# A change to a kernel

A Trainium2 kernel in raw Bass. Each change is traced through the code before it is run; then its result is given, and at the end why.

## The inputs

From the reference program:

~~~python
D_MODEL = 1024
BATCH = 1
SEQ = 1024
DEPTH = 1
DEC_BATCH = 8
DEC_SEQ = 4
PAST_LEN = 8192
PAGE_SIZE = 128
SSM_D_INNER = 1536
SSM_HEAD_DIM = 64
SSM_HEADS = SSM_D_INNER // SSM_HEAD_DIM
SSM_GROUPS = 4
SSM_HEADS_PER_GROUP = SSM_HEADS // SSM_GROUPS
SSM_STATE = 128
SSM_CONV = 4
SSM_CHUNK = 128
SSM_CONV_DIM = SSM_D_INNER + 2 * SSM_GROUPS * SSM_STATE
GM_WIDTH = 512
GM_GROUPS = 4
GM_GROUP_DIM = GM_WIDTH // GM_GROUPS
GM_CHUNK = 128
IN_DIM = SSM_D_INNER + SSM_CONV_DIM + SSM_HEADS + 2 * GM_WIDTH
MEM_LEN = 256
MEM_HEADS = 4
MEM_HEAD_DIM = D_MODEL // MEM_HEADS
MOE_GROUPS = 4
MOE_EXPERTS_PER_GROUP = 4
MOE_EXPERTS = MOE_GROUPS * MOE_EXPERTS_PER_GROUP
MOE_TOP_K = 2
MOE_D_FF = 512
MOE_BLOCK = 128
NORM_EPS = 1e-6
kernel_name = 'hybrid_ssd_gmlp_hmoe_decode_step'
~~~

The reference program's inputs, by name, type and shape:

~~~text
x_prompt: float32 [1, 1024, 1024]
x_sample: float32 [8, 4, 1024]
mem_prompt: float32 [1, 256, 1024]
state_ssm: float32 [1, 8, 24, 64, 128]
state_conv: float32 [1, 8, 3, 2560]
cache_mem_k: float32 [1, 8, 256, 4, 256]
cache_mem_v: float32 [1, 8, 256, 4, 256]
norm_mix: float32 [1, 1024]
w_in: float32 [1, 1024, 5144]
conv_w: float32 [1, 4, 2560]
conv_b: float32 [1, 2560]
dt_bias: float32 [1, 24]
a_log: float32 [1, 24]
d_skip: float32 [1, 24]
ssm_norm: float32 [1, 1536]
w_a_proj: float32 [1, 1536, 1024]
gm_ln_g: float32 [1, 512]
gm_ln_b: float32 [1, 512]
gm_ws: float32 [1, 4, 128, 128]
gm_bs: float32 [1, 4, 128]
w_b_proj: float32 [1, 512, 1024]
w_gate: float32 [1, 1024, 2048]
b_gate: float32 [1, 2048]
w_out: float32 [1, 1024, 1024]
norm_mem: float32 [1, 1024]
norm_memkv: float32 [1, 1024]
w_mem_q: float32 [1, 1024, 1024]
w_mem_k: float32 [1, 1024, 1024]
w_mem_v: float32 [1, 1024, 1024]
w_mem_o: float32 [1, 1024, 1024]
norm_ffn: float32 [1, 1024]
w_router_group: float32 [1, 1024, 4]
b_router_group: float32 [1, 4]
w_router_expert: float32 [1, 1024, 16]
b_router_expert: float32 [1, 4, 4]
w_expert_gate: float32 [1, 16, 1024, 512]
w_expert_up: float32 [1, 16, 1024, 512]
w_expert_down: float32 [1, 16, 512, 1024]
norm_final: float32 [1024]
~~~

## The kernel

This version passes the check below. Parts that the changes do not touch are left out, as marked.

~~~python
from contextlib import ExitStack
import numpy as np
import concourse.bass as bass
import concourse.mybir as mybir
from concourse.alu_op_type import AluOpType as ALU
ACT = mybir.ActivationFunctionType
AX = mybir.AxisListType.X
F32 = mybir.dt.float32
I32 = mybir.dt.int32
U32 = mybir.dt.uint32
F32R = mybir.dt.float32r
P = 128
BANK = 512
D = 1024
# ... lines 15 to 19 left out
NT = NC + 1
TP = NT * P
DK = D // P
H, HD, G, R, N = 24, 64, 4, 6, 128
DI = H * HD
GW = R * HD
CONV = 4
CD = DI + 2 * G * N
CF = CD // P
XF = DI // P
GM = 512
GMF = GM // P
ML, MH, MD = 256, 4, 256
MT = ML // P
# ... lines 34 to 40 left out
COL_V = COL_U + GM
# ... lines 42 to 47 left out
    def __init__(self, eng, sem, base=0):
        self.eng, self.sem, self.base, self.n = eng, sem, base, 0
# ... lines 50 to 57 left out
class Prog:
    def __init__(self, nc, d, out, stages):
        self.nc, self.d, self.out, self.stages = nc, d, out, stages
        self.ctx = ExitStack()
        self.names, self.sems, self.n_out = [], [], 0
    def sb(self, name, shape, dt=F32, ctx=None):
        if name in self.names:
            name = f"{name}_{len(self.names)}"
        self.names.append(name)
        return (ctx or self.ctx).enter_context(self.nc.sbuf_tensor(name, list(shape), dt))
    def sb_at(self, name, shape, dt=F32, ctx=None):
        t = self.sb(name, shape, dt, ctx)
        return t, self.nc.sbuf_base - int(np.prod(shape[1:])) * 4
    def alias(self, name, shape, at):
        return self.nc.alloc_sbuf_tensor_at(name, list(shape), F32R, offset=at)
    def alias32(self, name, shape, at):
        return self.nc.alloc_sbuf_tensor_at(name, list(shape), F32, offset=at)
# ... lines 75 to 77 left out
    def sem(self, name):
        s = self.nc.alloc_semaphore(name)
        self.sems.append(s)
        return s
# ... lines 82 to 87 left out
VEC_A = CONV * CF + CF
VEC = {"norm_mix": 0, "norm_mem": 8, "norm_memkv": 16, "norm_ffn": 24, "b_gate": 32, "ssm_norm": 48}
VEC_B = 60
def stage_constants(g, first):
    nc, d = g.nc, g.d
    ps = g.psum
    with ExitStack() as ctx:
# ... lines 95 to 98 left out
        def _(sp):
            first.load(sp)
# ... lines 101 to 123 left out
def stage_norm(g, tag, x, gain, dst, tiles, x_dram=None):
    nc, ps = g.nc, g.psum
    RING = 3
# ... lines 127 to 196 left out
class TurnedIn:
    def __init__(self, g, at):
        self.w = g.alias32("t_w", [P, 2, DK, P], at)
        self.s_w = [g.sem(f"t_w_loaded{i}") for i in range(2)]
        self.w_in = g.d["w_in"][0].rearrange("(k p) n -> p k n", p=P)
    def load(self, sp, q, col):
        sp.dma_start(self.w[:, q], self.w_in[:, :, col]).then_inc(self.s_w[q], 16)
class RowsIn:
    RING = 3
    def __init__(self, g, ctx):
        self.g = g
        self.x, self.gain = g.x_ring, g.gain_row[:]
        self.w, w_at = g.sb_at("r_w", [P, 2, DK, BANK], ctx=ctx)
# ... lines 210 to 220 left out
    def load_vectors(self, sp):
        g = self.g
        for i, (name, n) in enumerate((("conv_w", CONV * CF), ("conv_b", CF))):
            sp.dma_start(self.va[i * CONV * CF:i * CONV * CF + n, :],
# ... lines 225 to 239 left out
    def load(self, sp):
        self.load_x(sp, 0)
        sp.dma_start(self.gain, self.g.flat["norm_mix"].partition_broadcast(P)).then_inc(self.s_gain, 16)
        for p in range(DK // 2):
            sp.dma_start(self.w[:, 0, 2 * p:2 * p + 2, :], self.w_in[:, 2 * p:2 * p + 2, COL_V:COL_V + BANK]
                         ).then_inc(self.s_w0[p], 16)
        for t in range(1, self.RING):
            self.load_x(sp, t)
def stage_rows(g, first):
# ... lines 249 to 251 left out
    RING = first.RING
    NZ = DI // BANK
    TA, TB = 6, 3
    with ExitStack() as ctx:
# ... lines 256 to 274 left out
        s_w = [g.sem(f"r_w_loaded{i}") for i in range(2)]
# ... lines 276 to 295 left out
        PW, VB = 4, 5
# ... lines 297 to 310 left out
        def _(sp):
# ... lines 312 to 314 left out
            sp.dma_start(w[:, 1], w_in[:, :, first_col[1]:first_col[1] + BANK]).then_inc(s_w[1], 16)
# ... lines 316 to 325 left out
            for j in range(2, NZ + 1):
                sp.wait_ge(s_wl, PW * (j - 1))
                sp.wait_ge(s_mm, (j - 1) * NT)
                sp.dma_start(w[:, j % 2], w_in[:, :, first_col[j]:first_col[j] + BANK]).then_inc(s_w[j % 2], 16)
            sp.wait_ge(s_wl, PW * NZ)
            sp.wait_ge(s_mm, NZ * NT)
            for q in range(2):
                first.turned.load(sp, q, slice(COL_XBC + q * P, COL_XBC + (q + 1) * P))
# ... lines 334 to 342 left out
        def _(pe):
# ... lines 344 to 356 left out
            def turn_state():
                pe.wait_ge(s_ve, 1)
                for f in range(CF):
# ... lines 360 to 432 left out
        def _(act):
# ... lines 434 to 457 left out
            def w_high(j):
                if j:
                    act.wait_ge(s_w[j % 2], 16 * ((j + 1) // 2))
# ... lines 461 to 534 left out
        def _(dve):
# ... lines 536 to 566 left out
            for c in range(2, NT):
# ... lines 568 to 580 left out
                if c == 4:
                    dve.wait_ge(s_stt, 1)
                    nc.vector.tensor_copy(g.cst[:].rearrange("p f r -> p (f r)"), ps[:, VB, 0:CF * 3 * NB]).then_inc(s_ve, 1)
# ... lines 584 to 613 left out
                return P if c < NC else NS
            for c in range(NT):
                n = rows(c)
                if c == NC:
                    dve.wait_ge(s_vs, 16 * QC)
                nc.vector.bn_stats(st[0:n, c, :], g.v[0:n, c, :]).then_inc(s_v, 1)
                dve.wait_ge(s_v, c + 1)
                nc.vector.bn_aggr(mv[0:n, c, :], st[0:n, c, :]).then_inc(s_vm, 1)
            dve.wait_ge(s_vr, 1)
            vc = Chain(dve, s_v, NT)
            for c in range(NT):
                n = rows(c)
                v = g.v[0:n, c, :]
                vc.done(nc.vector.tensor_scalar(v, v, mv[0:n, c, 0:1], rs[0:n, c:c + 1], ALU.subtract, ALU.mult))
                vc.done(nc.vector.tensor_tensor(v, v, g.lng[0:n], ALU.mult))
                nc.vector.tensor_tensor(v, v, g.lnb[0:n], ALU.add).then_inc(s_vo, 1)
        @block.gpsimd
        def _(pool):
            for t in range(NT):
                pool.wait_ge(s_sq, t + 1)
                nc.gpsimd.tensor_scalar(xs[:, t:t + 1], xs[:, t:t + 1], 1.0 / D, EPS, ALU.mult, ALU.add).then_inc(s_ms, 1)
                pool.wait_ge(s_ms, t + 1)
                nc.gpsimd.tensor_tensor(xs[:, t:t + 1], xs[:, t:t + 1], g.mhalf[:, 0:1], ALU.pow).then_inc(s_xr, 1)
                if t == NC - 2:
                    pool.wait_ge(s_tr, NC - RING + 1)
                    nc.gpsimd.memset(x[:, NC % RING, :], 0.0).then_inc(s_xz, 1)
            pool.wait_ge(s_vm, NT)
            nc.gpsimd.tensor_scalar(rs[:], mv[:, :, 1], 1.0, EPS, ALU.mult, ALU.add).then_inc(s_vm, 1)
            pool.wait_ge(s_vm, NT + 1)
            nc.gpsimd.tensor_tensor(rs[:], rs[:], g.mhalf[:, 0:NT], ALU.pow).then_inc(s_vr, 1)
CB_S = CONV - 1 + SEQ
CB_B = CONV - 1 + LS
CB_W = CB_S + NB * CB_B
CB_OUT = CB_W - (CONV - 1)
def stage_turned(g, first):
    nc, ps = g.nc, g.psum
    hh, hl = g.hT_high, g.hT_low
    WT, GB = 6, 7
    with ExitStack() as ctx:
        w, s_w = first.w, first.s_w
        wh = g.sb("t_w_high", [P, 2, DK, P], F32R, ctx=ctx)
        wl = g.sb("t_w_low", [P, 2, DK, P], F32R, ctx=ctx)
        cb = g.sb("t_conv_in", [P, 2, CB_W], ctx=ctx)
        ca = g.sb("t_conv_out", [P, 2, CB_W], ctx=ctx)
        wr = g.sb("g_w_rows", [P, G, P], ctx=ctx)
        wT = g.sb("g_wT", [P, G, P], ctx=ctx)
        ws = g.sb("g_w_sample", [NS, G, NS], ctx=ctx)
        sg = g.sb("g_sums", [P, G, T], ctx=ctx)
        s_gw, s_gws, s_gz, s_gt, s_gT, s_gm, s_gb, s_gu = (g.sem("g_" + n) for n in (
            "w_loaded", "ws_loaded", "zeroed", "w_turned", "w_ready", "product", "biased", "gated"))
        s_mm = g.sem("t_product")
        s_wh, s_wl = g.sem("t_w_high_ready"), g.sem("t_w_low_ready")
        s_pf = g.sem("t_psum_free")
        s_z = g.sem("t_zeroed")
        s_in = g.sem("t_conv_in_ready")
        s_st = g.sem("t_state_in")
        s_c = g.sem("t_conv_chain")
        s_co = g.sem("t_conv_done")
# ... lines 672 to 677 stand in the diff
        def sample_view(ap, lo, n):
            return ap[:, CB_S:CB_S + NB * CB_B].rearrange("p (b j) -> p b j", j=CB_B)[:, :, lo:lo + n]
        @block.sync
        def _(sp):
            sp.dma_start(wr[:], g.d["gm_ws"][0].rearrange("g t s -> t g s")).then_inc(s_gw, 16)
            def pair(i):
                for q in range(2):
                    sp.wait_ge(s_wl, i * 2 + q + 1)
                    first.load(sp, q, bass.ds(i * 2 * P + COL_XBC + q * P, P))
            for i in range(1, 4):
                pair(i)
            sp.wait_ge(s_gz, 1)
            with nc.allow_non_contiguous_dma(reason="4 x 4 corners"):
                for b in range(NB):
                    for gg in range(G):
                        src = g.d["gm_ws"][0, gg, 0:LS, 0:LS].rearrange("t s -> s t")
                        sp.dma_start(ws[LS * b:LS * b + LS, gg, LS * b:LS * b + LS], src).then_inc(s_gws, 16)
            with sp.Fori(4, CF // 2) as i:
                pair(i)
# ... lines 697 to 705 stand in the diff
            def tile(f):
                q = f % 2
                pe.wait_ge(s_wl, f + 3)
                pe.wait_ge(s_pf, f + 1)
                for n in range(3):
                    x = slice(n * SLAB, (n + 1) * SLAB)
                    for k in range(DK):
                        mm = matmul3(nc, ps[:, 3 * q + n, 0:SLAB], wh[:, q, k, :], wl[:, q, k, :],
                                     hh[:, k, x], hl[:, k, x], k == 0, k == DK - 1)
                mm.then_inc(s_mm, 1)
            def gating(c):
                if c:
                    pe.wait_ge(s_gb, c)
                for gg in range(G):
                    if c < NC:
                        mm = nc.tensor.matmul(ps[:, GB, gg * P:(gg + 1) * P], g.v[:, c, gg * P:(gg + 1) * P],
                                              wT[:, gg, :], start=True, stop=True)
                    else:
                        mm = nc.tensor.matmul(ps[:, GB, gg * NS:(gg + 1) * NS], g.v[0:NS, c, gg * P:(gg + 1) * P],
                                              ws[:, gg, :], start=True, stop=True)
                mm.then_inc(s_gm, 1)
            def lasts(r):
                if r:
                    pe.wait_ge(s_le, r)
                for k in range(8 if r < 2 else 4):
                    f = 8 * r + k
                    tr = nc.tensor.transpose(ps[0:27, 6 + k // 4, (k % 4) * P:(k % 4 + 1) * P],
                                             g.lasts[:, f, :], g.ident[:])
                tr.then_inc(s_lt, 1)
            tile(0)
            pe.wait_ge(s_gw, 16)
            for gg in range(G):
                tr = nc.tensor.transpose(ps[:, WT, gg * P:(gg + 1) * P], wr[:, gg, :], g.ident[:])
            tr.then_inc(s_gt, 1)
            tile(1)
            for c in range(NC):
                tile(2 * c + 2)
                tile(2 * c + 3)
                if c == 0:
                    pe.wait_ge(s_gT, 1)
                gating(c)
            tile(CF - 2)
            pe.wait_ge(s_gT, 2)
            gating(NC)
            tile(CF - 1)
            tile(CF)
            pe.wait_ge(s_gb, NT)
            pe.wait_ge(s_ls, CF + 2)
            for r in range(3):
                lasts(r)
                tile(CF + r + 1)
        @block.scalar
        def _(act):
            act.sem_inc(s_pf, 2)
            def high(f, n, q):
                act.wait_ge(s_w[q], n * 16)
                nc.scalar.activation(wh[:, q], w[:, q], ACT.Copy).then_inc(s_wh, 1)
# ... lines 763 to 765 left out
            with act.Fori(0, CF // 2) as i:
# ... lines 767 to 777 left out
                for q in range(2):
# ... lines 779 to 783 left out
                    act.dma_start(g.x_scr[:, :, i * 2 + q, :].rearrange("c p t -> p c t"),
                                  ca[:, q, 0:SEQ].rearrange("p (c t) -> p c t", t=P)).then_inc(s_sto[q], 16)
            for f in range(GMF):
                act.wait_ge(s_mm, CF + f + 1)
# ... lines 788 to 790 left out
                if f + 2 < GMF:
                    high(CF + f + 2, (CF + f + 2) // 2 + 1, f % 2)
            for q in range(2):
                act.wait_ge(s_sto[q], 16 * (CF // 2))
        @block.vector
        def _(dve):
            nc.vector.memset(cb[:, :, 0:CONV - 1], 0.0).then_inc(s_z, 1)
            dve.sem_inc(s_co, 2)
            dve.sem_inc(s_wl, 2)
            def gating(c, dst):
                dve.wait_ge(s_gm, c + 1)
                nc.vector.tensor_tensor(dst, ps[:, GB, :].rearrange("p (g t) -> p g t", t=P), g.bs[:], ALU.add).then_inc(s_gb, 1)
# ... lines 803 to 807 left out
            def conv(i):
                for q in range(2):
# ... lines 810 to 814 left out
                    dve.wait_ge(s_sto[q], i * 16)
                    wk = [g.veca[:, bass.ds(f + j * CF, 1)] for j in range(CONV + 1)]
                    ch = Chain(dve, s_c, i * 6 + 3 * q)
                    ch.done(nc.vector.tensor_scalar(o, c[:, 0:CB_OUT], wk[0], wk[CONV], ALU.mult, ALU.add))
                    for j in range(1, CONV):
                        op = nc.vector.scalar_tensor_tensor(o, c[:, j:j + CB_OUT], wk[j], o, ALU.mult, ALU.add)
                        if j < CONV - 1:
                            ch.done(op)
                    op.then_inc(s_co, 1)
                    low(f + 2, q)
            conv(0)
            dve.wait_ge(s_gt, 1)
            nc.vector.tensor_tensor(wT[:], ps[:, WT, :].rearrange("p (g t) -> p g t", t=P), mid(g.tri[:], G),
                                    ALU.mult).then_inc(s_gT, 1)
            with dve.Fori(1, NC + 1) as i:
                conv(i)
                gating(i - 1, sg[:, :, bass.ds(i * P - P, P)])
            dve.wait_ge(s_gws, 16 * NB * G)
            nc.vector.tensor_tensor(ws[:], ws[:], mid(g.btri[:], G), ALU.mult).then_inc(s_gT, 1)
            conv(CF // 2 - 1)
            dve.wait_ge(s_gm, NT)
            for gg in range(G):
                op = nc.vector.tensor_tensor(sg[:, gg, SEQ:T].rearrange("p (b j) -> p b j", j=LS),
                                             ps[:, GB, gg * NS:(gg + 1) * NS].rearrange("p (b j) -> p b j", j=LS),
                                             mid(g.bs[:, gg, 0:LS], NB), ALU.add)
            op.then_inc(s_gb, 1)
            dve.wait_ge(s_gb, NT)
            for r in range(GMF):
                dve.wait_ge(s_pf, CF + r + 3)
                nc.vector.tensor_tensor(g.uT[:, r, :], g.uT[:, r, :], sg[:, r, :], ALU.mult).then_inc(s_gu, 1)
                if r + 2 < GMF:
                    low(CF + r + 2, r % 2)
                if r < 3:
                    dve.wait_ge(s_lt, r + 1)
                    n = 8 if r < 2 else 4
                    nc.vector.tensor_copy(g.lrow[:, 8 * r * P:(8 * r + n) * P],
                                          ps[0:27, 6:6 + n // 4, :].rearrange("p b t -> p (b t)")).then_inc(s_le, 1)
        @block.gpsimd
        def _(pool):
            nc.gpsimd.memset(ws[:], 0.0).then_inc(s_gz, 1)
            pool.sem_inc(s_ls, 2)
            with pool.Fori(0, CF // 2) as i:
                for q in range(2):
                    f = i * 2 + q
                    pool.wait_ge(s_co, f + 1)
                    nc.gpsimd.tensor_copy(sample_view(cb[:, q, :], 0, CONV - 1),
                                          g.cst[:, f, :].rearrange("p (b j) -> p b j", j=CONV - 1)).then_inc(s_st, 1)
                    pool.wait_ge(s_pf, f + 3)
                    nc.gpsimd.tensor_copy(g.lasts[:, f, 0:CONV - 1], cb[:, q, SEQ:SEQ + CONV - 1])
                    nc.gpsimd.tensor_copy(g.lasts[:, f, CONV - 1:27].rearrange("p (b j) -> p b j", j=CONV - 1),
                                          sample_view(cb[:, q, :], LS, CONV - 1)).then_inc(s_ls, 1)
def stage_ssd(g):
    nc, ps = g.nc, g.psum
    hh, hl = g.hT_high, g.hT_low
    w_gate = g.d["w_gate"][0].rearrange("(k p) n -> p k n", p=P)
    XW = R * HD
    TR, YO, RB, YD, ST, GB = 0, 1, 2, 4, 5, 6
    gain = VEC["ssm_norm"]
    STEPS = NC * G
    GT = 2 * DK
    DR = 2 + 2 * R
# ... lines 876 to 881 stand in the diff
        xrb = g.sb("s_xrow", [P, 2, XW + P], ctx=ctx)
        xdt = g.sb("s_xdt", [P, 2, XW], ctx=ctx)
        xdd = g.sb("s_xdd", [P, 2, XW], ctx=ctx)
        xsk = g.sb("s_xskip", [P, 2, XW], ctx=ctx)
        cbm = g.sb("s_cb", [P, 2, P], ctx=ctx)
        att = g.sb("s_att", [P, 2, R, P], ctx=ctx)
        y = g.sb("s_y", [P, 2, XW], ctx=ctx)
        yz = g.sb("s_yz", [P, G, XW], ctx=ctx)
        yn = g.sb("s_yn", [P, 2, XW], ctx=ctx)
        yst = g.sb("s_yT", [P, 2, 3, P], ctx=ctx)
        junk = g.sb("s_junk", [P, XW], ctx=ctx)
# ... lines 893 to 899 stand in the diff
        s_in = [g.sem(f"s_xbc_loaded{i}") for i in range(G)]
        s_zin = [g.sem(f"s_z_loaded{i}") for i in range(G)]
        s_dl = [g.sem(f"s_sums_loaded{i}") for i in range(2)]
        s_yst = [g.sem(f"s_y_stored{i}") for i in range(2)]
        s_tx, s_yo, s_rb, s_yd, s_st, s_yt = (g.sem("s_" + x) for x in (
            "x_turned", "cb_and_yoff", "differences", "ydiag", "new_state", "y_turned"))
        s_xr, s_e, s_ss, s_yn, s_ye = (g.sem("s_" + x) for x in (
            "x_rows", "exp", "squares", "y_normed", "yT_written"))
        s_dc, s_mn, s_cbm, s_att, s_y1, s_y2, s_h = (g.sem("s_" + x) for x in (
            "sums_patterns", "differences_clamped", "cb_masked", "att", "y1", "y2", "h_updated"))
        s_xdd, s_hd, s_y3, s_yz, s_ms, s_rs = (g.sem("s_" + x) for x in (
            "xdd", "h_decayed", "y3", "yz", "mean", "rstd"))
        s_ht, s_ho = g.sem("s_h_turned"), g.sem("s_h_rows_ready")
        s_w = [g.sem(f"s_w_loaded{i}") for i in range(2)]
        s_wh, s_wl = g.sem("s_w_high_ready"), g.sem("s_w_low_ready")
        s_gm, s_ge = g.sem("s_gate_product"), g.sem("s_gate_read")
        s_go = g.sem("s_gate_waited")
        s_gst = [g.sem(f"s_gate_stored{i}") for i in range(2)]
        block = ctx.enter_context(nc.Block("ssd"))
        def before(c, gg, k, first, do):
            if gg >= k:
                do(c, gg - k)
            elif not first:
                do(c - 1, gg - k + G)
        def after(k, m, do):
            n = STEPS + m - k
            if n < STEPS:
                do(n // G, n % G)
        def chunks(eng, body):
            body(0, True, False)
            with eng.Fori(1, NC - 1) as c:
                body(c, False, False)
            body(NC - 1, False, True)
        def slabs(gg):
            return (0, 1) if gg == 0 else (2,) if gg == 1 else (3, 4) if gg == 2 else (5,)
        @block.sync
        def _(sp):
            def load(c, gg):
                x = g.x_scr[c].rearrange("p f t -> p f t")
                sp.dma_start(xin[:, gg, 0:3, :], x[:, 3 * gg:3 * gg + 3, :]).then_inc(s_in[gg], 16)
                sp.dma_start(xin[:, gg, 3:5, :], x[:, XF + gg:CF:G, :]).then_inc(s_in[gg], 16)
            def load_z(c, gg):
                sp.dma_start(zin[:, gg, :], g.z_scr[c][:, gg * XW:(gg + 1) * XW]).then_inc(s_zin[gg], 16)
            def load_sums(c, gg):
                q, hs, ts = gg % 2, slice(R * gg, R * gg + R), bass.ds(c * P, P)
                sp.dma_start(dec[0:2, q, 0:DW_].bitcast(F32).rearrange("s (r t) -> s r t", t=P), g.acs_scr[0:2, hs, ts]).then_inc(s_dl[q], 16)
                for i in range(2):
                    sp.dma_start(dec[2 + R * i:2 + R * i + R, q, DW_:DW_ + P].bitcast(F32), g.acs_scr[2 + i, hs, ts]).then_inc(s_dl[q], 16)
            def store_y(c, gg):
                n, q = c * 4 + gg, gg % 2
                sp.wait_ge(s_ye, n + 1 + 4)
                sp.dma_start(g.y_scr[3 * gg:3 * gg + 3, :, bass.ds(c * P, P)].rearrange("f p t -> p f t"),
                             yst[:, q]).then_inc(s_yst[q], 16)
            def load_w(i, q):
                sp.dma_start(w[:, q], w_gate[:, :, bass.ds(i * P, P)]).then_inc(s_w[q], 16)
            def body(c, first, last_):
                for gg in range(G):
                    n = c * 4 + gg
                    sp.wait_ge(s_rb, n + 1)
                    if gg < 2:
                        load_sums(c, gg + 2)
                    elif not last_:
                        load_sums(c + 1, gg - 2)
                    if not last_:
                        sp.wait_ge(s_yo, n + 1)
                        load(c + 1, gg)
                    def next_z(cc, g2):
                        sp.wait_ge(s_yz, cc * 4 + g2 + 1)
                        load_z(cc + 1, g2)
                    if not (last_ and gg >= 2):
                        before(c, gg, 2, first, next_z)
                    before(c, gg, 4, first, store_y)
                    if gg % 2 and not last_:
                        i = 2 * c + gg // 2
# ... lines 974 to 985 stand in the diff
                store_y(NC - 1, gg)
            sp.wait_ge(s_ho, 1)
            sp.dma_start(g.out["ssm_p"], ho).then_inc(g.s_out, g.stored())
            for q in range(2):
                sp.wait_ge(s_yst[q], 16 * (STEPS // 2))
            sp.wait_ge(g.s_out, 16 * g.n_out)
        @block.tensor
        def _(pe):
            pe.wait_ge(s_dc, 1)
            def front(c, gg):
                n, q = c * 4 + gg, gg % 2
                xb = xin[:, gg]
                pe.wait_ge(s_in[gg], c * 32 + 32)
                pe.wait_ge(s_xr, n)
                pe.wait_ge(s_ye, n)
                for j in range(4):
                    tr = nc.tensor.transpose(ps[:, TR, j * P:(j + 1) * P], xb[:, j, :], g.ident[:])
                tr.then_inc(s_tx, 1)
                pe.wait_ge(s_y1, n)
                pe.wait_ge(s_h, n + 1)
                nc.tensor.matmul(ps[:, YO, XW:XW + P], xb[:, 3, :], xb[:, 4, :], start=True, stop=True)
                nc.tensor.matmul(ps[:, YO, 0:XW], xb[:, 4, :], h[:, gg, :], start=True, stop=True).then_inc(s_yo, 1)
                pe.wait_ge(s_dl[q], c * 96 + (gg // 2) * 48 + 48)
                pe.wait_ge(s_mn, n)
                for j in range(2):
                    mm = nc.tensor.matmul(ps[:, RB + j, 0:XW], dec[:, q, DW_:DW_ + P], dec[:, q, j * XW:(j + 1) * XW],
                                          start=True, stop=True)
                mm.then_inc(s_rb, 1)
            def turn(c, gg):
                n, q = c * 4 + gg, gg % 2
                pe.wait_ge(s_yn, n + G + 1)
                pe.wait_ge(s_ye, n + 4)
                pe.wait_ge(s_xr, min(n + 5, STEPS) if isinstance(c, int) else n + 5)
                for j in range(3):
                    tr = nc.tensor.transpose(ps[:, TR, j * P:(j + 1) * P], yn[:, q, j * P:(j + 1) * P], g.ident[:])
                tr.then_inc(s_yt, 1)
            def back(c, gg):
                n, q = c * 4 + gg, gg % 2
                pe.wait_ge(s_att, n + 1)
                pe.wait_ge(s_y2, n)
                for r in range(R):
                    mm = nc.tensor.matmul(ps[:, YD, r * HD:(r + 1) * HD], att[:, q, r, :],
                                          xdt[:, q, r * HD:(r + 1) * HD], start=True, stop=True)
                mm.then_inc(s_yd, 1)
                pe.wait_ge(s_xdd, n + 1)
                pe.wait_ge(s_h, n + G)
                nc.tensor.matmul(ps[:, ST, 0:XW], xrb[:, q, XW:XW + P], xdd[:, q, :], start=True,
                                 stop=True).then_inc(s_st, 1)
            def gate(c, s):
                q, n = s // 3, s % 3
                if n == 0:
                    pe.wait_ge(s_wl, c * 2 + q + 1)
                pe.wait_ge(s_ge, c * 6 + s + 1)
                x = slice(n * SLAB, (n + 1) * SLAB)
                for k in range(DK):
                    mm = matmul3(nc, ps[:, GB + s % 2, 0:SLAB], wh[:, q, k, :], wl[:, q, k, :],
                                 hh[:, k, x], hl[:, k, x], k == 0, k == DK - 1)
# ... lines 1043 to 1061 left out
            for j in range(XF):
# ... lines 1063 to 1066 left out
        def _(act):
            act.sem_inc(s_st, 2)
            act.sem_inc(s_yd, 2)
            act.sem_inc(s_yn, G)
            act.sem_inc(s_ye, 4)
            act.sem_inc(s_ge, 2)
            def high(i, q, n):
                act.wait_ge(s_w[q], n * 16)
# ... lines 1075 to 1106 left out
            def read(c, s):
# ... lines 1108 to 1112 left out
                act.sem_inc(s_go, 1)
# ... lines 1114 to 1236 left out
def stage_ssd_sample(g, merge):
# ... lines 1238 to 1240 left out
    RING, OUTS, PT = 5, 3, 3
# ... lines 1242 to 1245 left out
    E0, D0, M0, S0, K0 = 0, XF * NB, XF * NB + H, XF * NB + H + NB, XF * NB + H + NB + R
    with ExitStack() as ctx:
        hnew = g.alias32("q_h_new", [P, OUTS, NB, N], g.big_at)
        bm_at = g.big_at + OUTS * NB * N * 4
        bm = g.alias("q_b_masked", [P, NB, G * N], bm_at)
        hT = g.alias32("q_hT", [P, 2, NB, XW], bm_at + NB * G * N * 4)
        h0 = g.alias32("q_h0", [P, RING, NB, N], bm_at + (NB * G * N + 2 * NB * XW) * 4)
# ... lines 1253 to 1262 left out
        et = g.sb("q_etot", [P, XF, NB], ctx=ctx)
# ... lines 1264 to 1288 left out
        def _(sp):
            def load(u):
                sp.dma_start(h0[:, u % RING], h_in[u]).then_inc(s_h0[u % RING], 16)
            for u in range(RING):
                load(u)
            for gg in range(G):
                sp.dma_start(zin[gg * NS:(gg + 1) * NS, :], g.z_scr[c][0:NS, gg * XW:(gg + 1) * XW]).then_inc(s_z, 16)
            for q in range(2):
                merge.load(sp, 0, q)
            for u in range(XF):
                sp.wait_ge(s_hn, u + 1)
                sp.dma_start(h_out[u], hnew[:, u % OUTS]).then_inc(s_ho[u % OUTS], 16)
                if u + RING < XF:
                    load(u + RING)
                elif (u - XF + RING) % 2 == 0:
                    i = (u - XF + RING) // 2
# ... lines 1305 to 1307 left out
        def _(pool):
            for b in range(NB):
                op = nc.gpsimd.tensor_tensor(cm[:, b], g.xbs[:, XF + G:CF, :], mid(g.colmask[:, b, :], G), ALU.mult)
            op.then_inc(s_cm, 1)
            pool.wait_ge(s_et, 1)
            for u in range(XF):
# ... lines 1314 to 1319 left out
        def _(pe):
# ... lines 1321 to 1327 left out
            for j in range(XF):
# ... lines 1329 to 1333 left out
            for f in range(XF + G):
# ... lines 1335 to 1338 left out
            for gg in range(G):
                nc.tensor.matmul(ps[0:NS, CB, gg * NS:(gg + 1) * NS], g.xbs[:, XF + gg, :], g.xbs[:, XF + G + gg, :],
# ... lines 1341 to 1395 left out
            for u in range(XF):
                if u + 1 < XF:
# ... lines 1398 to 1408 left out
        def _(act):
            act.wait_ge(s_p, 1)
            act.wait_ge(s_tb, 1)
            nc.scalar.activation(et[:].rearrange("p j b -> p (j b)"), ps[:, TA, E0:E0 + XF * NB], ACT.Exp).then_inc(s_et, 1)
# ... lines 1413 to 1423 left out
            for u in range(XF):
# ... lines 1425 to 1433 left out
        def _(dve):
# ... lines 1435 to 1470 left out
            for u in range(XF):
# ... lines 1472 to 1490 left out
            nc.vector.tensor_tensor(g.yT[:, :, SEQ:T].rearrange("p (g k) t -> p k g t", k=PT),
                                    ps[:, 0, 0:XW].rearrange("p (k g t) -> p k g t", g=G, t=NS),
                                    g.vecb[:, gain:gain + XF].rearrange("p (g k) -> p k g", k=PT).unsqueeze(3)
                                    .to_broadcast([P, PT, G, NS]), ALU.mult)
class MergeIn:
    KT = XF + GMF
    KS = (slice(XF, KT), slice(0, XF))
    def __init__(self, g, at):
        self.g, self.at = g, at
        self.w = g.alias32("m_w", [P, self.KT, P], at)
        self.s_w = [g.sem(f"m_w_loaded{i}") for i in range(2)]
# ... lines 1502 to 1504 left out
    def load(self, sp, f, q):
        sp.dma_start(self.w[:, self.KS[q]], self.src[q][:, :, bass.ds(f * P, P)]).then_inc(self.s_w[q], 16)
def stage_merge(g, first, query_w):
# ... lines 1508 to 1511 left out
    with ExitStack() as ctx:
# ... lines 1513 to 1518 left out
        s_w, s_yb, s_ho = first.s_w, first.s_yb, first.s_ho
# ... lines 1520 to 1531 left out
        def _(sp):
            def weights(f, q):
                sp.wait_ge(s_wl, f * 2 + q + 1)
                first.load(sp, f, q)
# ... lines 1536 to 1551 left out
            for i in range(3):
                sp.wait_ge(s_ho[i], 16 * (XF // 3))
# ... lines 1554 to 1557 left out
        def _(pe):
            def product(m, q, acts):
# ... lines 1560 to 1562 left out
                kt = XF if q else GMF
                for n in range(3):
                    x = slice(n * SLAB, (n + 1) * SLAB)
                    for k in range(kt):
                        if n == 0:
                            acts(k)
                        j = (0 if q else XF) + k
# ... lines 1570 to 1578 left out
        def _(act):
            def w_high(f, q):
                act.wait_ge(s_w[q], f * 16 + 16)
                act.wait_ge(s_mm, f * 2 + q + 1)
                nc.scalar.activation(wh[:, KS[q]], w[:, KS[q]], ACT.Copy, scale=0.5).then_inc(s_wh, 1)
            act.sem_inc(s_mm, 2)
# ... lines 1585 to 1588 left out
            for i in range(3):
                act.wait_ge(s_ho[i], 16 * (XF // 3))
            for t in range(XF):
# ... lines 1592 to 1607 left out
        def _(dve):
# ... lines 1609 to 1617 left out
            dve.sem_inc(s_wl, 2)
            dve.sem_inc(s_pr, 2)
# ... lines 1620 to 1624 left out
            for t in range(XF):
# ... lines 1626 to 1641 left out
def stage_out_query(g, x, x_dram, w, qT, qT_at, kv_at):
# ... lines 1643 to 1645 left out
    PW, AP_, MB, TB = 4, 3, 4, 6
    TPP = NT // AP_
    QC = P // NS
    with ExitStack() as ctx:
# ... lines 1650 to 1659 left out
        s_w = [[g.sem(f"v_w_loaded{j}_{p}") for p in range(PW)] for j in range(2)]
# ... lines 1661 to 1683 left out
        def _(sp):
            def load_w(j, p):
                sp.dma_start(w[:, 2 * p:2 * p + 2, :], wv[:, 2 * p:2 * p + 2, j * BANK:(j + 1) * BANK]).then_inc(s_w[j][p], 16)
# ... lines 1687 to 1697 left out
            for p in range(PW):
                sp.wait_ge(s_wl, p + 1)
                sp.wait_ge(s_mm, 1)
                load_w(1, p)
# ... lines 1702 to 1716 left out
        def _(pe):
# ... lines 1718 to 1763 left out
            for p in range(PW):
                pe.wait_ge(s_w[1][p], 16)
# ... lines 1766 to 1778 left out
        def _(act):
            act.sem_inc(s_pf, 2)
            def w_high(j, p):
                if j:
                    act.wait_ge(s_w[j][p], 16)
# ... lines 1784 to 1830 left out
        def _(dve):
            dve.sem_inc(s_ul, 2)
# ... lines 1833 to 1892 left out
def stage_memory(g, kT, vr):
    nc, ps, d = g.nc, g.psum, g.d
    wkv = [d[n][0].rearrange("(k p) n -> p k n", p=P) for n in ("w_mem_k", "w_mem_v")]
    KT, PB, RING, PW = 0, 4, 4, 4
    with ExitStack() as ctx:
# ... lines 1898 to 1904 left out
        s_w = [g.sem(f"k_w_loaded{i}") for i in range(RING)]
# ... lines 1906 to 1918 left out
        def _(sp):
            def load_w(i):
                j, p = i // PW, i % PW
                if i >= RING:
                    sp.wait_ge(s_wl, i - RING + 1)
                src = wkv[j // 2][:, 2 * p:2 * p + 2, (j % 2) * BANK:(j % 2 + 1) * BANK]
                sp.dma_start(w[:, i % RING], src).then_inc(s_w[i % RING], 16)
# ... lines 1926 to 1928 left out
            for i in range(4 * PW):
                load_w(i)
# ... lines 1931 to 1975 left out
        def _(act):
            def w_high(j, p):
                i = j * PW + p
                act.wait_ge(s_w[i % RING], 16 * (i // RING + 1))
# ... lines 1980 to 2031 left out
def stage_attention(g, qT, kT, vr, oT, mem_o):
# ... lines 2033 to 2037 left out
    with ExitStack() as ctx:
# ... lines 2039 to 2045 left out
        vs = g.sb("d_v", [P, 2, MT, D], ctx=ctx)
# ... lines 2047 to 2061 left out
        def _(sp):
            def load(ring, src, n, sem):
                sp.dma_start(ring[:, n % 2], src[n].rearrange("(t p) n -> p t n", p=P)).then_inc(sem[n % 2], 16)
            for n in range(2):
                load(kr, k_in, n, s_k)
                load(vs, v_in, n, s_v)
            for n in range(2, NB):
                sp.wait_ge(t_tr, 2 * (n - 1))
                load(kr, k_in, n, s_k)
                sp.wait_ge(t_o, n - 1)
                load(vs, v_in, n, s_v)
# ... lines 2073 to 2080 left out
        def _(pe):
# ... lines 2082 to 2137 left out
            def sample_values(n):
                pe.wait_ge(t_pc, n + 1)
                pe.wait_ge(s_v[n % 2], 16 * (n // 2 + 1))
                for t in range(MT):
                    for h in range(MH):
                        mm = nc.tensor.matmul(ps[h * NS:(h + 1) * NS, OS, 0:MD], pTs[:, t, h * NS:(h + 1) * NS],
                                              vs[:, n % 2, t, h * MD:(h + 1) * MD],
# ... lines 2145 to 2267 left out
def stage_o_router(g, act_T, w, x, m):
    nc, ps, d = g.nc, g.psum, g.d
    NR = NG + NE
    PW, MB, TQ, LG, PR, CN, TB = 4, 4, 4, 6, 7, 0, 1
# ... lines 2272 to 2276 left out
    with ExitStack() as ctx:
# ... lines 2278 to 2319 left out
        ge = g.alias32("o_reached", [P, PAIRS, NCOL + 1], late)
        late += 32 * ((PAIRS * (NCOL + 1) * 4 + 31) // 32)
        ohp = g.alias32("o_lane_onehot", [P, PAIRS, P], late)
        ohb = g.alias32("o_block_onehot", [P, PAIRS, 2, NCOL], late + PAIRS * P * 4)
        s_gr, s_w, s_xst = g.sem("o_gain_loaded"), g.sem("o_w_loaded"), [g.sem(f"o_xg_stored{i}") for i in range(2)]
# ... lines 2325 to 2339 left out
        def _(sp):
            sp.dma_start(gr[:], g.flat["norm_ffn"].partition_broadcast(P)).then_inc(s_gr, 16)
            sp.wait_ge(s_wz, 1)
            with nc.allow_non_contiguous_dma(reason="20 columns of the routers"):
                sp.dma_start(wr[:, :, 0:NG], d["w_router_group"][0].rearrange("(k p) n -> p k n", p=P)).then_inc(s_w, 16)
                sp.dma_start(wr[:, :, NG:NR], d["w_router_expert"][0].rearrange("(k p) n -> p k n", p=P)).then_inc(s_w, 16)
            sp.dma_start(rb[:, 0:NG], g.flat["b_router_group"].partition_broadcast(P)).then_inc(s_w, 16)
            sp.dma_start(rb[:, NG:NR], g.flat["b_router_expert"].partition_broadcast(P)).then_inc(s_w, 16)
# ... lines 2348 to 2387 left out
        def _(pe):
# ... lines 2389 to 2435 left out
            pe.wait_ge(s_w, 64)
# ... lines 2437 to 2666 left out
def stage_experts(g, m):
    nc, ps, d = g.nc, g.psum, g.d
    X, GA, UP, HT, DN = 0, 2, 3, 4, 5
    with ExitStack() as ctx:
        raw, s_w = g.pieces, g.s_piece
# ... lines 2672 to 2700 left out
        s_lss, s_lms, s_lrs, s_ly, s_lo = ([g.sem(f"e_{w}_{n}") for w in ("before", "last")] for n in (
            "squares", "mean", "rstd", "ready", "stored"))
# ... lines 2703 to 2733 left out
        def _(sp):
            def load(e, pieces):
                for p in pieces:
                    if p < GU:
                        sp.wait_ge(s_wl, (e - 1) * GU + p + 1)
                    else:
                        sp.wait_ge(s_dl, (e - 1) * DW + p - GU + 1)
                    g.load_piece(sp, e, p)
            load(1, range(GU))
            with sp.Fori(0, NE - 2) as e:
                load(e + 2, range(GU))
                load(e + 1, range(GU, PIECES))
            load(NE - 1, range(GU, PIECES))
# ... lines 2747 to 2757 left out
        def _(pool):
            def gather(b):
                pool.wait_ge(s_xt, b + 1)
                pool.sem_inc(s_go, 1)
                nc.gpsimd.tensor_copy(idx[:], tab[:, bass.ds(b, 1)]).then_inc(s_ix, 1)
                pool.wait_ge(s_ix, b + 1)
                pool.sem_inc(s_go, 1)
# ... lines 2765 to 2767 left out
            def finish(b):
                pool.wait_ge(s_oc, b + 1)
                pool.sem_inc(s_go, 1)
                nc.gpsimd.tensor_copy(rows[:], tab[:, bass.ds(b, 1)]).then_inc(s_rw, 1)
                pool.wait_ge(s_rw, b + 1)
                pool.sem_inc(s_go, 1)
# ... lines 2774 to 2777 left out
                pool.sem_inc(s_of, 1)
# ... lines 2779 to 2785 left out
            pool.sem_inc(s_main, 1)
            gather(nb + 2)
            pool.wait_ge(s_oc, nb)
            pool.sem_inc(s_go, 1)
# ... lines 2790 to 2814 left out
            for c in range(NT):
                if c == EARLY:
                    pool.wait_ge(s_o, nb * 16)
                    pool.sem_inc(s_of, 1)
# ... lines 2819 to 2831 left out
            pool.sem_inc(s_go, 1)
        @block.tensor
        def _(pe):
            pe.sem_inc(s_xt, 1)
# ... lines 2836 to 2893 left out
        def _(act):
# ... lines 2895 to 2900 left out
            def high(e, p):
                act.wait_ge(s_w[p], e * 16 + 16)
                copy_(wh[:, p, :], raw[:, p, :]).then_inc(s_wh, 1)
            def high_down(e, p):
                act.wait_ge(s_w[p], e * 16 + 16)
# ... lines 2906 to 2962 left out
            act.sem_inc(s_of, 1)
# ... lines 2964 to 3044 left out
def build(nc, d, out, stages=99):
# ... lines 3046 to 3049 left out
        a = d[n]
        names = " ".join("abcd"[:len(a.shape)])
        flat[n] = a.rearrange(f"{names} -> ({names})") if len(a.shape) > 1 else a
    g.flat = flat
    g.x_scr = nc.dram_tensor("x_scr", [NC, P, CF, P], F32, kind="Internal").ap()
    g.z_scr = nc.dram_tensor("z_scr", [NT, P, DI], F32, kind="Internal").ap()
    g.h_scr = nc.dram_tensor("h_scr", [T + P, D], F32, kind="Internal").ap()
    g.gate_scr = nc.dram_tensor("gate_scr", [2 * DK, P, T], F32, kind="Internal").ap()
    g.merged_scr = nc.dram_tensor("merged_scr", [DK, P, T], F32, kind="Internal").ap()
    g.y_scr = nc.dram_tensor("y_scr", [XF, P, SEQ], F32, kind="Internal").ap()
    g.acs_scr = nc.dram_tensor("acs_scr", [4, H, SEQ], F32, kind="Internal").ap()
    g.res_scr = nc.dram_tensor("res_scr", [T + P, D], F32, kind="Internal").ap()
    with g.ctx as top:
        g.psum = top.enter_context(nc.psum_tensor("psum", [P, 8, BANK], F32))
        g.ident = g.sb("ident", [P, P])
        g.ones = g.sb("ones", [P, P])
        g.tri = g.sb("tri", [P, P])
        g.stri = g.sb("stri", [P, P])
        g.same = g.sb("same", [NS, NS])
        g.btri = g.sb("btri", [NS, NS])
        g.colmask = g.sb("colmask", [P, NB, NS])
        g.rowmask = g.sb("rowmask", [NS, NB])
        g.mhalf = g.sb("mhalf", [P, 16])
        g.eps = g.sb("eps", [P, 1])
        g.veca = g.sb("veca", [P, VEC_A])
        g.vecb = g.sb("vecb", [P, VEC_B])
        g.bhalf = g.sb("bhalf", [P, 2 * DK])
        g.s_out = nc.alloc_semaphore("outputs_stored")
        g.big, big_at = g.sb_at("big", [P, 2 * NT * D])
        g.big_at = big_at
        big1, big2 = g.big[:, 0:NT * D], g.big[:, NT * D:]
        g.R1, g.R2 = (b.rearrange("p (t n) -> p t n", n=D) for b in (big1, big2))
        g.R1T, g.R2T = (b.rearrange("p (k t) -> p k t", t=TP) for b in (big1, big2))
        g.R1_low = g.alias("R1_low", [P, DK, TP], big_at)
        g.mem_scratch = (g.alias32("mr", [P, MT, D], big_at)[:], g.alias32("memkv_gain", [P, D], big_at + 2 * MT * D * 4)[:],
                         g.alias32("k_rows", [P, MT, D], big_at + MT * D * 4)[:],
                         g.alias("mT_high", [P, DK, ML], big_at + (2 * MT + 1) * D * 4),
                         g.alias("mT_low", [P, DK, ML], big_at + (3 * MT + 1) * D * 4))
        g.hT_high = g.alias("hT_high", [P, DK, TP], big_at)
        g.hT_low = g.alias("hT_low", [P, DK, TP], big_at + NT * D * 4)
        def gain(name):
            return g.vecb[:, VEC[name]:VEC[name] + DK]
        def x_load(x):
            return [(x[:, 0:NC, :], d["x_prompt"][0].rearrange("(t p) n -> p t n", p=P)),
                    (x[0:NS, NC, :], d["x_sample"].rearrange("b t n -> (b t) n"))]
        with ExitStack() as mix:
            g.dtb = g.sb("dtb", [P, H], ctx=mix)
            g.dskip = g.sb("dskip", [P, H], ctx=mix)
            g.aneg = g.sb("aneg", [P, H], ctx=mix)
            g.dt = g.sb("dt", [P, NT, H], ctx=mix)
            g.dta = g.sb("dta", [P, NT, H], ctx=mix)
            g.acs = g.sb("acs", [P, NT, H], ctx=mix)
            g.eacs = g.sb("eacs", [P, NT, H], ctx=mix)
            g.etot = g.sb("etot", [P, NT, H], ctx=mix)
            g.dte = g.sb("dte", [P, NT, H], ctx=mix)
            g.xbs = g.sb("xbs", [P, CF, NS], ctx=mix)
            g.uT, u_at = g.sb_at("uT", [P, GMF, T], ctx=mix)
            g.acs_parts = (g.alias("acs_high", [H, 2, SEQ], u_at), g.alias("acs_low", [H, 2, SEQ], u_at + 2 * SEQ * 4))
# ... lines 3108 to 3114 stand in the diff
                g.cst = g.sb("cst", [P, CF, 3 * NB], ctx=vs)
                g.lasts = g.sb("lasts", [P, CF, 27], ctx=vs)
                with ExitStack() as ro:
                    first = RowsIn(g, ro)
                    stage_constants(g, first)
                    if stages < 2:
                        return
                    stage_rows(g, first)
                with ExitStack() as lr:
                    g.sb("t_w_place", [P, 2, DK, P], ctx=lr)
                    g.lrow = g.sb("lrow", [27, CD], ctx=lr)
                    stage_turned(g, first.turned)
                if stages < 3:
                    return
            g.renew_semaphores()
            stage_ssd(g)
            g.yT, y_at = g.sb_at("yT", [P, XF, T], ctx=mix)
            g.y_parts = (g.alias("yT_high", [P, XF, T], big_at), g.alias("yT_low", [P, XF, T], y_at))
            g.u_parts = (g.alias("uT_high", [P, GMF, T], big_at + XF * T * 4), g.alias("uT_low", [P, GMF, T], u_at))
            merge = MergeIn(g, y_at + XF * T * 4)
            stage_ssd_sample(g, merge)
            if stages < 4:
                return
            query_raw = g.alias32("v_w", [P, DK, BANK], OUT_W_AT)
            def query_w(sp, done):
                wv = d["w_out"][0].rearrange("(k p) n -> p k n", p=P)
                for p in range(4):
                    sp.dma_start(query_raw[:, 2 * p:2 * p + 2, :], wv[:, 2 * p:2 * p + 2, 0:BANK]).then_inc(done, 16)
            stage_merge(g, merge, query_w)
        g.renew_semaphores()
        with ExitStack() as at:
            qT, qT_at = g.sb_at("qT", [P, DK, T], ctx=at)
            kT, kT_at = g.sb_at("kT", [P, DK, ML], ctx=at)
            vr = g.sb("vr", [P, MT, D], ctx=at)
            stage_out_query(g, g.R2, x_load(g.R2), query_raw, qT, qT_at, kT_at)
            if stages < 5:
                return
            stage_memory(g, kT, vr)
            mem_o = g.alias32("a_w", [P, 2, DK, BANK], MEM_O_AT)
            stage_attention(g, qT, kT, vr, g.R1T, mem_o)
        g.renew_semaphores()
        with ExitStack() as mo:
            m = Tables(g, mo)
            place_pieces(g)
            stage_o_router(g, g.R1T, mem_o, g.R2, m)
            if stages < 7:
                return
            stage_experts(g, m)
_OUTS = [("y_p", (1, SEQ, D)), ("y_s", (NB, LS, D)), ("ssm_p", (1, 1, H, HD, N)), ("conv_p", (1, 1, CONV - 1, CD)),
         ("mk", (1, 1, ML, MH, MD)), ("mv", (1, 1, ML, MH, MD)), ("ssm_s", (1, NB, H, HD, N)),
         ("conv_s", (1, NB, CONV - 1, CD)), ("gv", (1, NB, LS, GM))]
STAGES = 99
def kernel(**inputs):
    import concourse.bacc as bacc
    from concourse.bass_utils import run_bass_kernel_spmd
    nc = bacc.Bacc("TRN2", target_bir_lowering=False, num_devices=1)
    arrays, d = {}, {}
# ... lines 3172 to 3187 left out
~~~

## The check

Each version is built for the chip and then run in the instruction-level simulator with its race detector on. The run must end, and the outputs must be finite and agree with the reference within bounds. A version can fail by a data race, a semaphore race, a deadlock, NaN or inf, wrong values, a read of memory that it has not written, or a refusal by the build. The simulator fills memory that was never written with NaN and refuses most reads of bytes that still belong to an earlier tile.

## Change 1, to the kernel above

~~~diff
--- before.py
+++ after.py
@@ -672,6 +672,7 @@
         s_so = g.sem("t_silu_done")
         s_sto = [g.sem(f"t_stored{i}") for i in range(2)]
         s_ls = g.sem("t_lasts")
+        s_scan = g.sem("t_scan_operands_loaded")
         s_lt = g.sem("t_lasts_turned")
         s_le = g.sem("t_lasts_rows")
         block = ctx.enter_context(nc.Block("turned"))
@@ -697,9 +698,19 @@
             for j in range(GMF):
                 sp.wait_ge(s_wl, CF + j + 1)
                 first.load(sp, j % 2, slice(COL_U + j * P, COL_U + (j + 1) * P))
+            sp.wait_ge(s_gb, NT)
+            w_gate = g.d["w_gate"][0].rearrange("(k p) n -> p k n", p=P)
+            for q in range(2):
+                sp.dma_start(g.scan_w[:, q], w_gate[:, :, q * P:(q + 1) * P]).then_inc(s_scan, 16)
+            for q in range(2):
+                sp.wait_ge(s_sto[q], 16 * (CF // 2))
+            for gg in range(G):
+                sp.dma_start(g.scan_x[:, gg, 0:3, :], g.x_scr[0][:, 3 * gg:3 * gg + 3, :]).then_inc(s_scan, 16)
+                sp.dma_start(g.scan_x[:, gg, 3:5, :], g.x_scr[0][:, XF + gg:CF:G, :]).then_inc(s_scan, 16)
             sp.wait_ge(s_le, 3)
             sp.dma_start(g.out["conv_p"], g.lrow[0:CONV - 1, :]).then_inc(g.s_out, g.stored())
             sp.dma_start(g.out["conv_s"], g.lrow[CONV - 1:27, :]).then_inc(g.s_out, g.stored())
+            sp.wait_ge(s_scan, 16 * (2 + 2 * G))
             sp.wait_ge(g.s_out, 16 * g.n_out)
         @block.tensor
         def _(pe):
@@ -876,6 +887,7 @@
     DW_ = R * P
     with ExitStack() as ctx:
         xin = g.sb("s_xin", [P, G, 5, P], ctx=ctx)
+        w = g.sb("s_w", [P, 2, DK, P], ctx=ctx)
         zin = g.sb("s_zin", [P, G, XW], ctx=ctx)
         ho = g.big[:, 0:DI].rearrange("p (f n) -> p f n", n=N)
         dec = g.sb("s_sums", [DR, 2, DW_ + P], F32R, ctx=ctx)
@@ -893,7 +905,6 @@
         h = g.sb("s_h", [P, G, XW], ctx=ctx)
         ss = g.sb("s_ss", [P, G], ctx=ctx)
         rs = g.sb("s_rs", [P, G], ctx=ctx)
-        w = g.sb("s_w", [P, 2, DK, P], ctx=ctx)
         wh = g.sb("s_w_high", [P, 2, DK, P], F32R, ctx=ctx)
         wl = g.sb("s_w_low", [P, 2, DK, P], F32R, ctx=ctx)
         ge = g.sb("s_gate_tanh", [P, 2, T], ctx=ctx)
@@ -974,12 +985,13 @@
                         sp.wait_ge(s_wl, i + 1)
                         load_w(i + 2, gg // 2)
             for q in range(2):
-                load_w(q, q)
+                sp.sem_inc(s_w[q], 16)
+            for gg in range(G):
+                sp.sem_inc(s_in[gg], 32)
             sp.wait_ge(s_dc, 1)
             for gg in range(2):
                 load_sums(0, gg)
             for gg in range(G):
-                load(0, gg)
                 load_z(0, gg)
             chunks(sp, body)
             for gg in range(G):
@@ -3108,7 +3120,9 @@
             g.x_ring = g.alias32("x_ring", [P, RowsIn.RING, D], u_at)
             g.gain_row = g.alias32("gain_row", [P, D], u_at + RowsIn.RING * D * 4)
             with ExitStack() as vs:
-                g.v = g.sb("v", [P, NT, GM], ctx=vs)
+                g.v, v_at = g.sb_at("v", [P, NT, GM], ctx=vs)
+                g.scan_x = g.alias32("scan_x", [P, G, 5, P], v_at)
+                g.scan_w = g.alias32("scan_w", [P, 2, DK, P], v_at + G * 5 * P * 4)
                 g.lng = g.sb("lng", [P, GM], ctx=vs)
                 g.lnb = g.sb("lnb", [P, GM], ctx=vs)
                 g.bs = g.sb("bs", [P, G, P], ctx=vs)
~~~

### Trace

1. The diff, hunk by hunk.
   - `stage_turned` gains the semaphore `s_scan`.
   - Its sync block waits `s_gb` at NT and loads two blocks of `w_gate` into `g.scan_w`. It then waits both `s_sto`, loads chunk 0 of `x_scr` into `g.scan_x`, and waits `s_scan` at 16 * (2 + 2 * G).
   - `stage_ssd` allocates `s_w` second, after `s_xin`, and drops the later allocation.
   - Its sync block replaces `load_w(q, q)` by `sp.sem_inc(s_w[q], 16)` and `load(0, gg)` by `sp.sem_inc(s_in[gg], 32)`.
   - `build` takes `v_at` and places `scan_x` and `scan_w` over `g.v`.

2. Sizes and addresses. NC = 8 and NT = 9, since SEQ is 1024. `g.v` holds 9 * 512 * 4 = 18432 bytes per partition. `scan_x` holds 4 * 5 * 128 * 4 = 10240 and `scan_w` holds 2 * 8 * 128 * 4 = 8192, together exactly 18432. Nothing spills into `g.lng`. Each size is a multiple of 32, so `sb_at`, which subtracts the raw size, returns the true start.

3. Do `s_xin` and `s_w` land on the same bytes? `v` is the first allocation of `vs`. `ro`, `lr` and then `vs` close before `stage_ssd`. Only `renew_semaphores` stands between, and `yT` is allocated after that stage. The first allocation of `stage_ssd` therefore starts at `v_at`, with `[P, G, 5, P]`, and the next at `v_at + 10240`, with `[P, 2, DK, P]`. Shapes, strides and dtype match both aliases. The other scan buffers only shift; total size is unchanged.

4. Who still reads `g.v` when `scan_w` arrives? In the turned stage the printed readers are PE's matmuls in `gating(c)`: `g.v[:, c, ...]` for c = 0..7 and `g.v[0:NS, c, ...]` for c = 8. Each group ends in `mm.then_inc(s_gm, 1)`. VectorE waits `s_gm` at c + 1 before the add that increments `s_gb`. The loop `Fori(1, NC + 1)` makes 8 increments and the final `op.then_inc(s_gb, 1)` makes the ninth. `sp.wait_ge(s_gb, NT)` asks for 9, so all nine groups have read `v`. The matmul increment is attached to the last matmul, and the Trainium skill (TensorE page) states that matmuls complete in program order.

5. The output `gv` may be stored from `g.v` in the rows stage, whose sync tail is left out. Whether that store is awaited there cannot be settled from the printed lines. No printed line shows it pending.

6. Is `x_scr[0]` complete? ScalarE stores tile f = 2i + q with `.then_inc(s_sto[q], 16)` for i = 0..9, as CF = 20. The first trip brings 16, the fifth 80, the last 160. The sync wait is 16 * 10 = 160 on both parities. Chunk 0 is a slice of every one of the 20 stores, so both full counts are needed and both are waited. The full count means that the data has landed, per the Trainium skill (DMA page).

7. Are the right elements loaded? `load(0, gg)` read `x[:, 3 * gg:3 * gg + 3, :]` into entries 0..2 and `x[:, XF + gg:CF:G, :]`, two tiles, into 3..4. The new lines name the same slices: for gg = 3, tiles 9..11 and 15, 19. For the gate, `load_w(q, q)` took columns q * P onward of `w_gate`, as do the new lines.

8. Could the new sync waits deadlock? They stand after all four GMF weight loads, and the 16 corner loads are issued earlier still. Tiles 20..23, the final gating, the convolutions and the stores need no later sync instruction. `s_le` comes from VectorE and PE, which do not wait on `s_scan`. The `conv_p` store is only later. No cycle forms.

9. Does sharing `s_scan` leave an ambiguous wait? It takes 2 + 8 = 10 DMAs of 16, and the only wait is for 160. Every increment is required, so partial completions cannot satisfy it. That wait precedes the block's end and the renewal of semaphores. The total number of semaphores in this group cannot be formed from the printed lines.

10. Counts in the scan. `high` waits `s_w[q]` at n * 16, with n = 1 for the first block. The seed gives 16. The next load, `load_w(i + 2, gg // 2)`, follows `s_wl` at i + 1, hence follows consumption, and raises it to 32. PE's `front` waits `s_in[gg]` at c * 32 + 32: 32 for c = 0 by the seed. `load(c + 1, gg)` follows `s_yo` at n + 1, which PE raises after its own wait, and brings 64; at c = 7 the value is 256, from 7 loads of 32 plus the seed. Old and new totals agree.

11. Is a seeded DMA semaphore accepted? The Trainium skill (DMA page) says to dedicate a semaphore to DMA and have it at 0 at first DMA use. Here `s_w` stands at 16 and `s_in` at 32 when their first DMA is issued. The arithmetic stays in multiples of 16 and each increment is ordered with its wait. A builder or simulator check on this mix is unknown behaviour, so it remains a risk.

12. Who writes the bytes read as `s_xin` and `s_w`? The DMAs under the names `scan_x` and `scan_w` write all 18432 bytes on 128 partitions, and sync awaits them before the block ends. No instruction in between writes there. A check by name rather than by bytes would object; the printed lines do not show one.

13. The riskiest new access is the write of `scan_w` over `g.v`, closed by `sp.wait_ge(s_gb, NT)`. The read of `x_scr` is closed by the two `s_sto` waits. The forecast is a pass, with doubt left by the seeded DMA semaphores, the changed names and the unseen `gv` store.

Verdict before the run: it passes the check (chance of passing: 74 in 100).

### Result

The version read memory that it had not written, or went out of bounds.

~~~text
RuntimeError: Attempt to read data for sbuf tensor s_w (id: 77) accessed memory that's potentially conflicting with
  - scan_w_62 (line 74, 
~~~

## Trying a fix

Step 12 names the fault: ownership goes by tensor. The message has `s_w` (id: 77) read while its bytes belong to `scan_w_62`, allocated at line 74, in `alias32`; the rest is cut. `xin` repeats the slip with `scan_x`. Both reads need the alias, with the placeholders kept, as `t_w_place` does.

~~~diff
--- before.py
+++ after.py
@@ -887,6 +887,7 @@
     DW_ = R * P
     with ExitStack() as ctx:
-        xin = g.sb("s_xin", [P, G, 5, P], ctx=ctx)
-        w = g.sb("s_w", [P, 2, DK, P], ctx=ctx)
+        g.sb("s_xin_place", [P, G, 5, P], ctx=ctx)
+        g.sb("s_w_place", [P, 2, DK, P], ctx=ctx)
+        xin, w = g.scan_x, g.scan_w
         zin = g.sb("s_zin", [P, G, XW], ctx=ctx)
         ho = g.big[:, 0:DI].rearrange("p (f n) -> p f n", n=N)
~~~

The preloads, the later loads and every read in the scan now use the same two tensors, so no read meets bytes owned under another name. The two unread placeholders hold the 18432 bytes, so addresses and the space total are unchanged. Shapes match, and `t_w_place` with `TurnedIn` is a passing precedent. What remains is the DMA semaphores seeded at 16 and 32, whose later increments the first fault may have hidden, so a pass is likely but not certain. Chance of passing: 86 in 100.

The patched version passed the check.

The run confirms that reading through `g.scan_x` and `g.scan_w` satisfies the check, and that the seeds on `s_w` and `s_in` pass in the simulator; the patched version was not run on a chip. Addresses, transfers, waits and values are those of the failing version, so the patch only quiets the check. The lines that read `w` in the scan, and the one that gives `TurnedIn` its address, are left out; the pass bears out the first, and that `t_w_place` covers `t_w` is inferred. It gives up no overlap and no part of the change.

## Why change 1 failed

The deciding rule stands in the check's text: the simulator "refuses most reads of bytes that still belong to an earlier tile". Before the change, `load_w(q, q)` and `load(0, gg)` wrote the first data under the same names that the stage reads.

By the code, the preload DMAs wrote those bytes and `sp.wait_ge(s_scan, 16 * (2 + 2 * G))` awaited them. Only the checker objects to this read; a chip was not run.

The trace in hindsight. Step 12 came to the fault and let it go with "A check by name rather than by bytes would object; the printed lines do not show one." The check's own text already gave the rule on earlier tiles. Step 3 is right that addresses and shapes agree, but that does not settle under which name the bytes may be read. Step 13 then ranked the write of `scan_w` over `g.v` as the riskiest new access and forecast a pass, though the read of `s_w` was the access refused.

The kernel before the change shows the safe form: `g.sb("t_w_place", [P, 2, DK, P], ctx=lr)` only holds the space, while `stage_turned` reads `first.w`, the very alias `t_w` that `TurnedIn.load` writes.

These recounts hold: 18432 bytes, 160 on each `s_sto`, 160 on `s_scan`, and 256 on `s_in` at c = 7. Step 8 miscounted the corner loads: the loops over NB = 8 and G = 4 issue 32, not 16, which leaves its order argument as it was.

Step 11 named a second risk, DMA semaphores raised before their first DMA. The patched version keeps both seeds and passes, so they did not cause the refusal. The DMA page's rule of 0 at first use remains unanswered for the chip, not run.

To carry over. When a change preloads bytes under an alias for a later stage, check that the later stage reads them through that same alias. Most reads through a new tensor allocated at the same address are refused by this simulator unless the bytes that they read have first been written through that new tensor.
